# A change to a kernel

A Trainium2 kernel in Tile. Each change is traced through the code before it is run; then its result is given, and at the end why.

## The inputs

From the reference program:

~~~python
D_MODEL = 1024
BATCH = 1
SEQ = 1024
DEPTH = 2
GRID_W = 64
CTX_LEN = 256
N_MIXERS = 2
EPS = 1e-6
CHUNK = 128
A_WIDTH = 2 * D_MODEL
A_GROUPS = 8
A_GROUP_DIM = A_WIDTH // A_GROUPS
HEAD_DIM = 64
N_HEADS = D_MODEL // HEAD_DIM
N_KV_HEADS = 4
Q_PER_KV = N_HEADS // N_KV_HEADS
WINDOW = 128
BLOCK = 128
ROPE_THETA = 10000.0
N_FREQ = HEAD_DIM // 4
QKV_DIM = (N_HEADS + 2 * N_KV_HEADS) * HEAD_DIM
FFN_DIM = 2816
CONV_W = 3
N_LAYERS_A = (DEPTH + 1) // 2
N_LAYERS_B = DEPTH // 2
kernel_name = "hybrid_gmlp_swa_convglu_dit"
_drawn_inputs = setup_inputs
def setup_inputs(seed: int = 0) -> dict:
    key = jax.random.key(seed)
    ks = jax.random.split(key, 24)
    n = lambda k, shape: jax.random.normal(k, shape, jnp.float32)
    D, E, F = D_MODEL, A_WIDTH, FFN_DIM
    return {
        "x": n(ks[0], (BATCH, SEQ, D)),
        "c": n(ks[1], (BATCH, D)),
        "ctx": n(ks[2], (BATCH, CTX_LEN, D)),
        "c_ctx": n(ks[3], (D,)),
        "ada_w": n(ks[4], (DEPTH, D, 6 * D)) * (0.5 * D ** -0.5),
        "ada_b": n(ks[5], (DEPTH, 6 * D)) * 0.01,
        "norm_g": 1.0 + 0.05 * n(ks[6], (DEPTH, 4, D)),
        "a_w_in": n(ks[7], (N_LAYERS_A, D, 2 * E)) * D ** -0.5,
        "a_ln_g": 1.0 + 0.05 * n(ks[8], (N_LAYERS_A, E)),
        "a_ln_b": 0.02 * n(ks[9], (N_LAYERS_A, E)),
        "a_w_s": n(ks[10], (N_LAYERS_A, A_GROUPS, CHUNK, CHUNK)) * CHUNK ** -0.5,
        "a_b_s": 1.0 + 0.05 * n(ks[11], (N_LAYERS_A, A_GROUPS, CHUNK)),
        "a_w_out": n(ks[12], (N_LAYERS_A, E, D)) * E ** -0.5,
        "b_w_qkv": n(ks[13], (N_LAYERS_B, D, QKV_DIM)) * D ** -0.5,
        "b_b_qkv": 0.02 * n(ks[14], (N_LAYERS_B, QKV_DIM)),
        "b_sink": n(ks[15], (N_LAYERS_B, N_HEADS)),
        "b_w_o": n(ks[16], (N_LAYERS_B, N_HEADS * HEAD_DIM, D)) * (N_HEADS * HEAD_DIM) ** -0.5,
        "f_w_up": n(ks[17], (DEPTH, D, 2 * F)) * D ** -0.5,
        "f_conv_w": n(ks[18], (DEPTH, CONV_W, F)) * CONV_W ** -0.5,
        "f_conv_b": 0.02 * n(ks[19], (DEPTH, F)),
        "f_w_down": n(ks[20], (DEPTH, F, D)) * F ** -0.5,
    }
def setup_inputs(seed=0):
    import zlib
    import numpy as np
    out = dict(_drawn_inputs(seed))
    spreads = {}
    factors = {'a_ln_g': 5.141, 'a_ln_b': 8.0, 'a_b_s': 5.321, 'b_sink': 8.0, 'f_conv_b': 7.998}
    for name, (base, spread) in spreads.items():
        noise = np.random.default_rng([zlib.crc32(name.encode()), seed]).standard_normal(out[name].shape)
        drawn = base * np.exp(spread * noise) if base else spread * noise
        out[name] = __import__('jax').numpy.asarray(drawn.astype(out[name].dtype))
    for name, factor in factors.items():
        out[name] = (out[name] * factor).astype(out[name].dtype)
    return out
~~~

## The kernel

This version passes the check below. Parts that the changes do not touch are left out, as marked.

~~~python
from contextlib import ExitStack
import numpy as np
import concourse.bass as bass
import concourse.tile as tile
from concourse import mybir
from concourse.masks import make_identity
from concourse._compat import with_exitstack
F32 = mybir.dt.float32
F32R = mybir.dt.float32r
AF = mybir.ActivationFunctionType
ALU = mybir.AluOpType
P = 128
D = 1024
KD = D // P
SEQ = 1024
CTX = 256
E = 2048
FFN = 2816
NF = FFN // P
EPS = 1e-6
BIG = 1.0e30
HD = 64
NH = 16
NKV = 4
FB = 4
@with_exitstack
def hybrid_kernel(
    ctx: ExitStack,
    tc: tile.TileContext,
    x_in, c_in, ctx_in, cctx_in, ada_w, ada_b, norm_g, w_in, ln_g, ln_b, w_s, b_s,
    w_out, w_qkv, b_qkv, sink_in, w_o, w_up, conv_w, conv_b, w_down, rope, out,
):
    nc = tc.nc
    pins = set()
    class Engine:
        def __init__(self, eng, name):
            self.eng, self.name = eng, name
        def __getattr__(self, op):
            fn = getattr(self.eng, op)
            def call(*a, **kw):
                ins = fn(*a, **kw)
                if self.name in pins:
                    tc.keep_in_program_order(ins)
                return ins
            return call
    V, S, G, T = Engine(nc.vector, "V"), Engine(nc.scalar, "S"), Engine(nc.gpsimd, "G"), Engine(nc.tensor, "T")
    Q = Engine(nc.sync, "Q")
    const = ctx.enter_context(tc.tile_pool(name="const", bufs=1))
    sb = ctx.enter_context(tc.tile_pool(name="sb", bufs=1))
    ps = ctx.enter_context(tc.tile_pool(name="ps", bufs=1, space=bass.MemoryType.PSUM))
    dr = ctx.enter_context(tc.tile_pool(name="dr", bufs=1, space=bass.MemoryType.DRAM))
    uid = [0]
    def nm(s):
        uid[0] += 1
        return f"{s}_{uid[0]}"
    def t_raw():
        return sb.tile([P, 1024], F32, name=nm("raw"), tag="raw", bufs=3)
    def t_row(dt=F32, shape=(P, 1024)):
        return sb.tile(list(shape), dt, name=nm("row"), tag="row", bufs=7)
    def t_tmp(shape=(P, 648), dt=F32):
        return sb.tile(list(shape), dt, name=nm("tmp"), tag="tmp", bufs=8)
    def t_big(shape, dt=F32R):
        return sb.tile(list(shape), dt, name=nm("big"), tag="big", bufs=8)
    def t_act(shape=(P, 2, 644), dt=F32R):
        return sb.tile(list(shape), dt, name=nm("act"), tag="act", bufs=6)
    def t_y(shape=(P, 5, 1024), dt=F32):
        return sb.tile(list(shape), dt, name=nm("y"), tag="y", bufs=1)
    def t_acc():
        return sb.tile([P, 1024], F32, name=nm("acc"), tag="acc", bufs=2)
    def t_gate():
        return sb.tile([P, 1024], F32, name=nm("gate"), tag="gate", bufs=2)
    def t_sm(w=2):
        return sb.tile([P, w], F32, name=nm("sm"), tag="sm", bufs=24)
    def t_w(tag, dt=F32R, shape=(P, 1024)):
        return sb.tile(list(shape), dt, name=nm(tag), tag=tag, bufs=4)
    def psA(shape=(P, 2, 512)):
        return ps.tile(list(shape), F32, name=nm("psA"), tag="psA", bufs=2)
    def psB(shape=(P, 512)):
        return ps.tile(list(shape), F32, name=nm("psB"), tag="psB", bufs=4)
    def wsplit(dview, a):
        raw = t_raw()
        Q.dma_start(raw.rearrange("p (a b) -> p a b", a=a), dview)
        hi, lo = t_w("wh"), t_w("wl")
        S.copy(hi, raw)
        V.tensor_sub(lo, raw, hi)
        return hi.rearrange("p (a b) -> p a b", a=a), lo.rearrange("p (a b) -> p a b", a=a)
    def w_cols(w, col):
        return wsplit(w[:, col:col + P].rearrange("(k p) n -> p k n", p=P), KD)
    def w_rows(w, row, col):
        return wsplit(w[row:row + 2 * P, col:col + 512].rearrange("(k p) n -> p k n", p=P), 2)
    def mm3(p, wh, wl, xh, xl, first, last):
        T.matmul(p, wh, xh, start=first, stop=False)
        T.matmul(p, wh, xl, start=False, stop=False)
        T.matmul(p, wl, xh, start=False, stop=last)
    vec = lambda v: v.rearrange("(k p) -> k p", p=P)
    def load_rows(dviews):
        R = sum(v.shape[0] for v in dviews)
        rows = t_tmp((P, P))
        o = 0
        for v in dviews:
            Q.dma_start(rows[o:o + v.shape[0], :], v)
            o += v.shape[0]
        return rows, R
    def cols_of(rows, R, name, wide=False):
        p = psA((P, P)) if wide else psB((P, P))
        T.transpose(out=p[:, :R], in_=rows[:R, :], identity=ident[:R, :R])
        cols = const.tile([P, R], F32, name=name)
        V.tensor_copy(cols, p[:, :R])
        return cols
    ident = const.tile([P, P], F32, name="ident")
    make_identity(nc, ident)
    ones = const.tile([P, P], F32, name="ones")
    G.memset(ones, 1.0)
    mhalf = const.tile([P, 1], F32, name="mhalf")
    G.memset(mhalf, -0.5)
    mone = const.tile([P, 2], F32, name="mone")
    G.memset(mone, -1.0)
    rstT = const.tile([P, 96], F32, name="rstT")
    modc = const.tile([P, 8, 2, 8], F32, name="modc")
    crows, cR = load_rows([vec(c_in[0]), vec(cctx_in)])
    S.activation(crows[:cR, :], crows[:cR, :], AF.Silu)
    ccols = cols_of(crows, cR, "ccols")
    slots = {}
    def mod_cols(l, m, s):
        if (l, m) not in slots:
            slots[(l, m)] = len(slots)
        return modc[:, slots[(l, m)], s, :]
    def finish_cols(l, m, s, p, ks):
        dst = mod_cols(l, m, s)[:, ks]
        V.tensor_tensor(out=dst, in0=p, in1=abcols[:, 48 * l + 8 * m:48 * l + 8 * m + 8][:, ks], op=ALU.add)
        if m in (1, 4):
            o = 32 * l + (0 if m == 1 else 16)
            V.scalar_tensor_tensor(out=dst, in0=dst, scalar=1.0, in1=ngcols[:, o:o + 8][:, ks],
                                   op0=ALU.add, op1=ALU.mult)
    def ada_steps(l, m, streams):
        accs = [t_acc() for _ in streams]
        for k in range(KD):
            raw = t_raw()
            Q.dma_start(raw, ada_w[l, k * P:(k + 1) * P, m * D:(m + 1) * D])
            for s, acc in zip(streams, accs):
                cc = ccols[:, 8 * s + k:8 * s + k + 1]
                if k == 0:
                    V.tensor_scalar(out=acc, in0=raw, scalar1=cc, scalar2=None, op0=ALU.mult)
                else:
                    V.scalar_tensor_tensor(out=acc, in0=raw, scalar=cc, in1=acc, op0=ALU.mult, op1=ALU.add)
            yield
        if m in (2, 5):
            bb, ng = t_row(), t_row()
            Q.dma_start(bb, ada_b[l, m * D:(m + 1) * D].partition_broadcast(P))
            Q.dma_start(ng, norm_g[l, 1 if m == 2 else 3].partition_broadcast(P))
            for s, acc in zip(streams, accs):
                g = t_gate()
                for h in range(2):
                    hs = slice(h * 512, (h + 1) * 512)
                    p = psB()
                    T.matmul(p, ones, acc[:, hs], start=True, stop=True)
                    V.tensor_tensor(out=g[:, hs], in0=p, in1=bb[:, hs], op=ALU.add)
                V.tensor_tensor(out=g, in0=g, in1=ng, op=ALU.mult)
                gates[(l, m, s)] = g
        else:
            for s, acc in zip(streams, accs):
                if (l, m) == (0, 0):
                    p = psB()
                    for k in range(KD):
                        T.matmul(p[:, k:k + 1], acc[:, k * P:(k + 1) * P], ones[:, 0:1], start=True, stop=True)
                    finish_cols(l, m, s, p[:, 0:KD], slice(0, KD))
                    continue
                tot = t_sm(KD)
                for q in range(2):
                    p = psB((P, 4, P))
                    for k in range(4):
                        kk = 4 * q + k
                        T.transpose(out=p[:, k, :], in_=acc[:, kk * P:(kk + 1) * P], identity=ident)
                    V.tensor_reduce(out=tot[:, 4 * q:4 * q + 4], in_=p, op=ALU.add, axis=mybir.AxisListType.X)
                finish_cols(l, m, s, tot, slice(0, KD))
        yield
    gates = {}
    def chain(*gens):
        for g in gens:
            yield from g
    def step(gen, n=1):
        for _ in range(n):
            next(gen, None)
    xs = [None] + [dr.tile([10 * P, D], F32, name=f"xs{i}") for i in range(1, 4)]
    xT = [dr.tile([P, KD, 10 * P], F32, name=f"xT{i}") for i in range(4)]
    vscr = [dr.tile([5 * P, E], F32, name=f"vscr{i}") for i in range(2)]
    qscr = dr.tile([SEQ, 2 * D], F32, name="qscr")
    qraw = dr.tile([3, P, 512], F32, name="qraw")
    oscr = dr.tile([P, KD, 2, SEQ], F32, name="oscr")
    woscr = dr.tile([2, KD, P, 2, 512], F32, name="woscr")
    def src_row(stage, t):
        if stage == 0:
            return x_in[0, t * P:(t + 1) * P, :] if t < 8 else ctx_in[0, (t - 8) * P:(t - 7) * P, :]
        return xs[stage][t * P:(t + 1) * P, :]
    nrst = [0]
    def rstd_of(src):
        junk = t_tmp((P, 1024), mybir.dt.bfloat16)
        r = rstT[:, nrst[0]:nrst[0] + 1]
        nrst[0] += 1
        ss = t_sm(1)
        S.activation(junk, src, AF.Square, accum_out=ss)
        G.tensor_scalar(out=ss, in0=ss, scalar1=1.0 / D, scalar2=EPS, op0=ALU.mult, op1=ALU.add)
        G.tensor_tensor(out=r, in0=ss, in1=mhalf, op=ALU.pow)
        return r
    def normed(src, dst):
        r = rstd_of(src)
        G.tensor_scalar(out=dst, in0=src, scalar1=r, scalar2=0.0, op0=ALU.mult, op1=ALU.add)
    def flip(stage, t, xn, wide=False):
        xt = t_row(shape=(P, KD, P))
        pw = psA((P, KD, P)) if wide else None
        pq = [pw[:, 4 * q:4 * q + 4, :] if wide else psB((P, 4, P)) for q in range(2)]
        for k in range(KD):
            T.transpose(out=pq[k // 4][:, k % 4, :], in_=xn[:, k * P:(k + 1) * P], identity=ident)
        for q in range(2):
            S.copy(xt[:, 4 * q:4 * q + 4, :], pq[q])
        S.dma_start(xT[stage][:, :, t * P:(t + 1) * P], xt)
        return xt
    def hk(hb, z, k):
        if (z, k // 2) not in hb:
            hb[z, k // 2] = t_big((P, 2, 648))
        return hb[z, k // 2][:, k % 2, :]
    def build(hb, stage, l, mi, segs, zeros, W):
        tms = {}
        def load(k):
            tms[k] = t_tmp()
            for a, b in zeros:
                G.memset(tms[k][:, a:b], 0.0)
            for col, tok, n in segs:
                Q.dma_start(tms[k][:, col:col + n], xT[stage][:, k, tok:tok + n])
        load(0)
        load(1)
        yield
        for k in range(KD):
            if k + 2 < KD:
                load(k + 2)
            tm = tms.pop(k)
            for col, tok, n in segs:
                s = 0 if tok < SEQ else 1
                V.tensor_scalar(out=tm[:, col:col + n], in0=tm[:, col:col + n],
                                scalar1=mod_cols(l, mi + 1, s)[:, k:k + 1], scalar2=mod_cols(l, mi, s)[:, k:k + 1],
                                op0=ALU.mult, op1=ALU.add)
            S.copy(hk(hb, 0, k)[:, 0:W], tm[:, 0:W])
            V.tensor_sub(hk(hb, 1, k)[:, 0:W], tm[:, 0:W], hk(hb, 0, k)[:, 0:W])
            yield
    def halo(hb, xt, l, mi, c, col):
        tm = t_sm(KD)
        V.tensor_tensor(out=tm, in0=xt[:, :, c], in1=mod_cols(l, mi + 1, 0), op=ALU.mult)
        V.tensor_tensor(out=tm, in0=tm, in1=mod_cols(l, mi, 0), op=ALU.add)
        for q in range(KD // 2):
            V.tensor_copy(hb[0, q][:, :, col], tm[:, 2 * q:2 * q + 2])
            V.tensor_sub(hb[1, q][:, :, col], tm[:, 2 * q:2 * q + 2], hb[0, q][:, :, col])
    def up_cols(p, w, hb, c0, hw, halves=(0, 1)):
        wh, wl = w
        for k in range(KD):
            for i, (a, z) in enumerate(((wh, 0), (wh, 1), (wl, 0))):
                b = hk(hb, z, k)
                for h in halves:
                    T.matmul(p[:, h, :hw], a[:, k, :], b[:, c0 + h * hw:c0 + (h + 1) * hw],
                             start=(k == 0 and i == 0), stop=(k == KD - 1 and i == 2))
    def wo_steps():
        for k in range(KD):
            raw = t_raw()
            Q.dma_start(raw, w_o[0, k * P:(k + 1) * P, :])
            hi, lo = t_w("wh"), t_w("wl")
            S.copy(hi, raw)
            V.tensor_sub(lo, raw, hi)
            for z, (w, eng) in enumerate(((hi, S), (lo, G))):
                eng.dma_start(woscr[:, k, :, z, :].rearrange("h p n -> p h n"),
                              w.bitcast(F32).rearrange("p (h n) -> p h n", h=2))
            yield
    active, mode = [], {"wide": False}
    def tick():
        for gen in list(active):
            if next(gen, 1):
                active.remove(gen)
    def flushes(wide=False):
        while active:
            mode["wide"] = wide
            tick()
            mode["wide"] = False
            yield
    def final_norm(stage, t, y, gate):
        xr = t_row()
        r = rstT[:, nrst[0]:nrst[0] + 1]
        nrst[0] += 1
        halves = [slice(0, 512), slice(512, 1024)]
        part = EPS
        for h, hs in enumerate(halves):
            if h == 0:
                Q.dma_start(xr, src_row(stage, t))
            ss = t_sm(1)
            S.activation(t_tmp((P, 512), mybir.dt.bfloat16), y[:, hs], AF.Square, accum_out=ss)
            G.tensor_scalar(out=ss, in0=ss, scalar1=1.0 / D, scalar2=part, op0=ALU.mult, op1=ALU.add)
            part = ss
            if h == 1:
                G.tensor_tensor(out=r, in0=ss, in1=mhalf, op=ALU.pow)
            V.tensor_tensor(out=y[:, hs], in0=y[:, hs], in1=gate[:, hs], op=ALU.mult)
            yield 0
        for hs in halves:
            V.scalar_tensor_tensor(out=xr[:, hs], in0=y[:, hs], scalar=r, in1=xr[:, hs], op0=ALU.mult, op1=ALU.add)
            Q.dma_start(out[0, t * P:(t + 1) * P, hs], xr[:, hs])
    def post_norm(stage, t, y, gate, on_flip=None):
        xr = t_row()
        Q.dma_start(xr, src_row(stage, t))
        r = rstd_of(y)
        yield 0
        scaled = V.scalar_tensor_tensor(out=y, in0=y, scalar=r, in1=gate, op0=ALU.mult, op1=ALU.mult)
        if stage != 2:
            tc.keep_in_program_order(scaled)
        V.tensor_tensor(out=xr, in0=xr, in1=y, op=ALU.add)
        yield 0
        normed(xr, y)
        S.dma_start(xs[stage + 1][t * P:(t + 1) * P, :], xr)
        yield 0
        yield 0
        xt = flip(stage + 1, t, y, mode["wide"])
        if on_flip:
            on_flip(t, xt)
    def lazy_y():
        box = []
        def y():
            if not box:
                box.append(t_y())
            return box[0]
        return y
    def down_group(w, f0, nf, acts, joff, y, first, order, last=None, build=iter(()), mids=()):
        units = {}
        def get(h, u):
            if (h, u) not in units:
                n = min(2, nf - 2 * u)
                units[(h, u)] = w_rows(w, (f0 + 2 * u) * P, h * 512)
            return units[(h, u)]
        part = {}
        def mms(h, i, fs):
            if (h, i) not in part:
                part[(h, i)] = psB()
            j = joff[i]
            for f in fs:
                wh, wl = get(h, f // 2)
                ah, al = acts[f // 2]
                mm3(part[(h, i)], ah[:, f % 2, j:j + P], al[:, f % 2, j:j + P], wh[:, f % 2, :], wl[:, f % 2, :],
                    f == 0, f == nf - 1)
        def one(h, i, f0=0):
            mms(h, i, range(f0, nf))
            p = part.pop((h, i))
            yv = y()[:, i, h * 512:(h + 1) * 512]
            if first:
                S.copy(yv, p)
            else:
                V.tensor_tensor(out=yv, in0=p, in1=yv, op=ALU.add)
        lead = {i: nf - 2 for i in order[:3]} if last is not None else {}
        step(build)
        if mids:
            mids[0]()
            for i in lead:
                mms(0, i, range(2))
# ... lines 357 to 368 left out
    def finisher(stage, tiles, y, gate, order, final, on_flip=None):
        halfway = {}
        def last(h, i):
            t = tiles[i]
            if h == 0:
                if final:
                    halfway[i] = final_norm(stage, t, y()[:, i, :], gate(t))
                    next(halfway[i])
                return
            tick()
            pn = halfway[i] if final else post_norm(stage, t, y()[:, i, :], gate(t), on_flip)
            next(pn)
            active.append(pn)
        return last
    LAT, MIX = [0, 1, 2, 3, 4], [5, 6, 7, 8, 9]
# ... lines 384 to 388 left out
    class AdaBlock:
# ... lines 390 to 403 left out
        def accum(self, ks):
            for k in ks:
                cc = ccols[:, k:k + 1]
                if k == 0:
                    V.tensor_scalar(out=self.av, in0=self.rvs[k], scalar1=cc, scalar2=None, op0=ALU.mult)
                else:
                    V.scalar_tensor_tensor(out=self.av, in0=self.rvs[k], scalar=cc, in1=self.av,
                                           op0=ALU.mult, op1=ALU.add)
        def total(self):
            k0, nk = self.k0, self.nk
            p = pts[k0][:, 1, 256:256 + 2 * nk]
            for s in range(2):
                for n in range(nk):
                    T.matmul(p[:, s * nk + n:s * nk + n + 1], self.av[:, s, n * P:(n + 1) * P], ones[:, 0:1],
                             start=True, stop=True)
        def finish(self):
            k0, nk = self.k0, self.nk
            p = pts[k0][:, 1, 256:256 + 2 * nk]
            for s in (1, 0):
                finish_cols(0, s, 0, p[:, s * nk:(s + 1) * nk], slice(k0, k0 + nk))
    raws, w0, pts, tms = {}, {}, {}, {}
    def w_load(u, nb=0):
        raws[nb, u] = t_raw()
        Q.dma_start(raws[nb, u].rearrange("p (a b) -> p a b", a=2),
                    w_in[0][u * 256:u * 256 + 2 * P, E + nb * 512:E + nb * 512 + 512]
                    .rearrange("(k p) n -> p k n", p=P))
    def w_hi(u, nb=0):
        hi, lo = t_w("wh"), t_w("wl")
        w0[nb, u] = (hi.rearrange("p (a b) -> p a b", a=2), lo.rearrange("p (a b) -> p a b", a=2))
        S.copy(hi, raws[nb, u])
        raws[nb, u] = (raws[nb, u], hi, lo)
    def w_lo(u, nb=0):
        raw, hi, lo = raws.pop((nb, u))
        V.tensor_sub(lo, raw, hi)
    def flip_x(k):
        pts[k] = psA()
        for i in range(5):
            T.transpose(out=pts[k][:, i // 4, (i % 4) * P:(i % 4 + 1) * P], in_=xn0[:, i, k * P:(k + 1) * P],
                        identity=ident)
    def x_hi(k):
        pt, tm = pts[k], t_tmp()
        gg, sh = mod_cols(0, 1, 0)[:, k:k + 1], mod_cols(0, 0, 0)[:, k:k + 1]
        S.activation(tm[:, 0:512], pt[:, 0, :], AF.Identity, bias=sh, scale=gg)
        S.activation(tm[:, 512:640], pt[:, 1, 0:128], AF.Identity, bias=sh, scale=gg)
        S.copy(hk(hb0, 0, k)[:, 0:640], tm[:, 0:640])
        tms[k] = tm
    def x_lo(k):
        V.tensor_sub(hk(hb0, 1, k)[:, 0:640], tms[k][:, 0:640], hk(hb0, 0, k)[:, 0:640])
    def head_mm(k, part):
        wh, wl = w0[0, k // 2]
        a, b = ((0, 0), (0, 1), (1, 0))[part]
        for i in range(5):
            T.matmul(pl0[i], hk(hb0, b, k)[:, i * P:(i + 1) * P], (wh, wl)[a][:, k % 2, :],
                     start=(k == 0 and part == 0), stop=(k == KD - 1 and part == 2))
    def cols_in(rows, R, name):
        p = psA((P, P))[:, :R]
        T.transpose(out=p, in_=rows[:R, :], identity=ident[:R, :R])
        cl = const.tile([P, R], F32, name=name)
        V.tensor_copy(cl, p)
        return cl
# ... lines 464 to 475 left out
        V.tensor_scalar(out=xn0[:, i, :], in0=xn0[:, i, :], scalar1=r, scalar2=None, op0=ALU.mult)
# ... lines 477 to 569 left out
    def more_cols():
        lnr, lR = load_rows([vec(ln_g[0]), vec(ln_b[0]), conv_b.rearrange("l (k p) -> (l k) p", p=P)])
        cr = [load_rows([conv_w[l].rearrange("i (k p) -> (i k) p", p=P)]) for l in range(2)]
        yield
        lncols = cols_of(lnr, lR, "lncols", True)
        cols["lng"], cols["lnb"] = lncols[:, 0:16], lncols[:, 16:32]
        for l in range(2):
            cols["cb", l] = lncols[:, 32 + NF * l:32 + NF * (l + 1)]
            yield
            cols["cw", l] = cols_of(*cr[l], f"cwcols{l}", True)
    wsc = [t_row(F32R, (P, 4, 2, P)) for _ in range(2)]
    Bs = [t_row(shape=(P, 8, P)) for _ in range(2)]
    def prep_ws():
        wt = t_row()
        Q.dma_start(wt.rearrange("p (g q) -> p g q", g=8), w_s[0].rearrange("g p q -> p g q"))
        bb = t_row()
        Q.dma_start(bb, b_s[0].rearrange("g p -> (g p)").partition_broadcast(P))
        wst = t_row()
        yield
        p = psA((P, 8, P))
# ... lines 590 to 592 left out
        for q in range(2):
            wq = wst[:, 512 * q:512 * q + 512].rearrange("p (g q) -> p g q", g=4)
            S.copy(wsc[q][:, :, 0, :], wq)
            V.tensor_sub(wsc[q][:, :, 1, :], wq, wsc[q][:, :, 0, :])
        yield
        p = psA((P, 8, P))
        for q in range(2):
            T.matmul(p[:, 4 * q:4 * q + 4, :], ones, wst[:, 512 * q:512 * q + 512], start=True, stop=True)
        for f in range(16):
            V.scalar_tensor_tensor(out=Bs[f // 8][:, f % 8, :], in0=p[:, f // 2, :],
# ... lines 603 to 605 left out
    def gmlp(si, hb, tiles, gate, extra, between, pre_last, on_flip=None, head=None):
        order = list(range(5))
        st = const.tile([P, 5, 24], F32, name=nm("st"))
# ... lines 609 to 612 left out
        for nb in range(4):
# ... lines 614 to 616 left out
            for u in range(4 if nb or not head else 0):
                wh, wl = nxt
                if u < 3:
                    nxt = w_rows(w_in[0], (u + 1) * 256, E + nb * 512)
# ... lines 621 to 624 left out
                for k in range(2):
                    kk = 2 * u + k
                    for i in range(5):
                        hs = slice(i * P, (i + 1) * P)
                        mm3(pl[i], hk(hb, 0, kk)[:, hs], hk(hb, 1, kk)[:, hs], wh[:, k, :], wl[:, k, :], kk == 0, kk == KD - 1)
                step(between)
                if nb > 0:
                    step(extra)
            for i in range(5):
                vt = t_tmp((P, 512))
                S.activation(vt, pl[i], AF.Gelu_apprx_tanh)
                V.bn_stats(out=st[:, i, nb * 6:(nb + 1) * 6], in_=vt)
# ... lines 637 to 641 left out
        G.tensor_scalar(out=rs, in0=mv[:, :, 1], scalar1=EPS, scalar2=None, op0=ALU.add)
        G.tensor_tensor(out=rs, in0=rs, in1=mhalf.to_broadcast([P, 5]), op=ALU.pow)
        V.scalar_tensor_tensor(out=nmr, in0=mv[:, :, 0], scalar=-1.0, in1=rs, op0=ALU.mult, op1=ALU.mult)
# ... lines 645 to 647 left out
        def v_load(f):
            vs = t_row(shape=(P, 5, P))
            Q.dma_start(vs, vscr[si][:, f * P:(f + 1) * P].rearrange("(i p) c -> p i c", p=P))
            for i in range(5):
                G.tensor_scalar(out=vs[:, i, :], in0=vs[:, i, :], scalar1=rs[:, i:i + 1],
                                scalar2=nmr[:, i:i + 1], op0=ALU.mult, op1=ALU.add)
            vh, vl = t_tmp((P, 5, P), F32R), t_tmp((P, 5, P), F32R)
            S.copy(vh, vs)
            V.tensor_sub(vl, vs, vh)
            vn[f] = (vh, vl)
        def u_part(f):
            w = ws.pop(f)
            if f + 1 < 16:
                ws[f + 1] = w_cols(w_in[0], (f + 1) * P)
            pu = psA()
            up_cols(pu, w, hb, 0, 320)
            u = t_tmp((P, 2, 320))
            S.activation(u, pu[:, :, 0:320], AF.Gelu_apprx_tanh)
            us[f] = u.rearrange("p a b -> p (a b)")
        def s_part(f, wide=False):
            vh, vl = vn.pop(f)
            uf = us.pop(f)
# ... lines 670 to 676 left out
            for i in range(5):
                p = pq[i // 2][:, i % 2, :]
                T.matmul(p, vh[:, i, :], wc.rearrange("p a b -> p (a b)"), start=True, stop=False)
                T.matmul(p[:, 0:P], vl[:, i, :], wc[:, 0, :], start=False, stop=True)
            s = t_tmp((P, 5, P))
            Bf = Bs[f // 8][:, f % 8, :]
            lg = cols["lng"][:, f:f + 1]
# ... lines 684 to 694 left out
            ah, al = acts[f // 2]
            S.copy(ah[:, f % 2, 0:640], sf)
            V.tensor_sub(al[:, f % 2, 0:640], sf, ah[:, f % 2, 0:640])
        groups = [(0, 2), (2, 4), (6, 4), (10, 6)]
        def group(g, last=None, build=iter(()), mids=()):
            f0, n = groups[g]
            down_group(w_out[0], f0, n, [acts[m] for m in range(f0 // 2, (f0 + n) // 2)], joff, y, g == 0, order,
                       last, build, mids)
# ... lines 703 to 717 left out
        acts[7] = (t_act(), t_act())
        group(3, finisher(0, tiles, y, gate, order, False, on_flip), pre_last(),
              (lambda: s_part(14, True), lambda: s_part(15, True)))
    def ffn(l, stage, hb, W, nb, tiles, joff, gate, final, extra, pre_last, n_extra=1, first_f=None):
        hw, nbh = W // 2, 1 if nb <= 512 else 2
# ... lines 723 to 731 left out
        def ab(f, fi, acts):
# ... lines 733 to 743 left out
            else:
# ... lines 745 to 749 left out
                else:
                    wb = w_cols(w_up[l], FFN + f * P)
                    pb = psA()
                    up_cols(pb, wb, hb, 2, bw, halves)
            a = t_tmp()
            S.copy(a[:, 0:W].rearrange("p (a b) -> p a b", a=2), pa[:, :, 0:hw])
            cv = t_tmp()
            c = cv[:, 0:nb]
            G.tensor_scalar(out=c, in0=a[:, 2:2 + nb], scalar1=cw[:, NF + f:NF + f + 1],
# ... lines 759 to 768 left out
            ah, al = acts[-1]
            S.copy(ah[:, fi % 2, 0:nb], c)
            V.tensor_sub(al[:, fi % 2, 0:nb], c, ah[:, fi % 2, 0:nb])
        for gi, gn in enumerate(groups):
# ... lines 773 to 779 left out
            if gi < len(groups) - 1:
                pend.append(lambda f0=f0, gn=gn, acts=acts, gi=gi:
                            down_group(w_down[l], f0, gn, acts, joff, y, gi == 0, order))
        down_group(w_down[l], f0, gn, acts, joff, y, False, order,
                   finisher(stage, tiles, y, gate, order, final), pre_last())
    hold = {}
    def gate_of(l, m):
        return lambda t: gates[(l, m, 0 if t < 8 else 1)]
    def flip0():
        xr = {}
        for n in range(len(MIX) + 1):
            if n < len(MIX):
                xr[n] = t_row()
                Q.dma_start(xr[n], src_row(0, MIX[n]))
                normed(xr[n], xr[n])
            if n >= 1:
                flip(0, MIX[n - 1], xr[n - 1], True)
            yield
    def pre_b0():
        hold["h"] = {}
        return build(hold["h"], 0, 0, 0, [(0, 5 * P, 3 * P), (3 * P, SEQ, 256)], [], 640)
# ... lines 801 to 803 left out
    def pre_f0a():
        hold["h"] = {}
        return build(hold["h"], 1, 0, 3, [(2, 0, 640)], [(0, 2), (642, 644)], 644)
    def on5(t, xt):
        if t == 5:
            halo(hold["h"], xt, 0, 3, 0, 642)
    gmlp(1, hold["h"], MIX, gate_of(0, 2), chain(ada_steps(0, 3, (0, 1)), ada_steps(0, 4, (0, 1))),
         flushes(True), pre_f0a, on5)
    def pre_f0b():
        hold["h2"] = {}
        return build(hold["h2"], 1, 0, 3, [(1, 639, 385), (388, SEQ, 256)], [(0, 1), (386, 388), (644, 648)], 648)
    ffn_a = hold["h"]
    ffn(0, 1, ffn_a, 644, 640, LAT, [i * P for i in range(5)], gate_of(0, 5), False,
        chain(flushes(), ada_steps(0, 5, (0, 1)), ada_steps(1, 0, (0, 1))), pre_f0b)
    def pre_qa():
        hold["h"] = {}
        return build(hold["h"], 2, 1, 0, [(0, 0, 640)], [], 640)
    ffn(0, 1, hold["h2"], 648, 644, MIX, [0, 128, 256, 386, 514], gate_of(0, 5), False,
        chain(flushes(), ada_steps(1, 1, (0, 1)), ada_steps(1, 3, (0,)), ada_steps(1, 4, (0,)), wo_steps()), pre_qa, 2)
    rp = t_row(shape=(P, 8, P))
    Q.dma_start(rp, rope.rearrange("(t p) c -> p t c", p=P))
    bqk = t_row()
    Q.dma_start(bqk, b_qkv[0, 0:1024].partition_broadcast(P))
    bkv = t_tmp((P, 512))
    Q.dma_start(bkv, b_qkv[0, 1024:1536].partition_broadcast(P))
    kst = [t_act((P, 5, 256), F32) for _ in range(2)]
    def rope_apply(dst, src, t, nh, scaled):
        o = 64 if scaled else 0
        Sb = rp[:, t, o + 32:o + 64].unsqueeze(1).to_broadcast([P, nh, 32])
        sv = src.rearrange("p (h j d) -> p h j d", j=2, d=32)
        dv = dst.rearrange("p (h j d) -> p h j d", j=2, d=32)
        w1 = t_tmp((P, 2, nh, 32))
        G.tensor_tensor(out=w1[:, 0], in0=sv[:, :, 1, :], in1=Sb, op=ALU.mult)
        G.tensor_tensor(out=w1[:, 1], in0=sv[:, :, 0, :], in1=Sb, op=ALU.mult)
        Cc = rp[:, t, o:o + 32].unsqueeze(1).unsqueeze(1).to_broadcast([P, nh, 2, 32])
        V.tensor_tensor(out=dv, in0=sv, in1=Cc, op=ALU.mult)
        V.tensor_tensor(out=dv[:, :, 0, :], in0=dv[:, :, 0, :], in1=w1[:, 0], op=ALU.subtract)
        V.tensor_tensor(out=dv[:, :, 1, :], in0=dv[:, :, 1, :], in1=w1[:, 1], op=ALU.add)
    kdup = {}
    def prep_k(t, kd=None):
        if kd is None:
            kd = t_tmp((P, NKV, 2, HD))
        kv = kst[t // 5][:, t % 5, :].rearrange("p (h d) -> p h d", h=NKV)
        for j in range(2):
            G.tensor_copy(kd[:, :, j, :], kv)
        kdup[t] = kd
    def qkv_post(t, blk, w):
        if blk == 2:
            V.tensor_tensor(out=w, in0=w, in1=bkv, op=ALU.add)
            kd = kst[t // 5][:, t % 5, :]
            if t < 8:
                rope_apply(kd, w[:, 0:256], t, NKV, False)
            else:
                V.tensor_copy(kd, w[:, 0:256])
# ... lines 858 to 860 left out
            VV = hold["VV"]
            S.copy(VV[:, t, :, 0:HD], vv)
            V.tensor_sub(VV[:, t, :, HD:P], vv, VV[:, t, :, 0:HD])
            return
        V.tensor_tensor(out=w, in0=w, in1=bqk[:, blk * 512:(blk + 1) * 512], op=ALU.add)
        qo = t_tmp((P, 512))
        rope_apply(qo, w, t, 8, True)
        qv = qo.rearrange("p (h d) -> p h d", h=8)
        qq = t_row(F32R, (P, 8, 2, HD))
        S.copy(qq[:, :, 0, :], qv)
        V.tensor_sub(qq[:, :, 1, :], qv, qq[:, :, 0, :])
        stores.append(lambda: S.dma_start(qscr[t * P:(t + 1) * P, blk * 1024:(blk + 1) * 1024],
                                          qq.rearrange("p a b c -> p (a b c)").bitcast(F32)))
    posts, stores = [], []
    def run_post(n=1):
        for _ in range(n):
            old = list(stores)
            stores.clear()
            if posts:
                posts.pop(0)()
            for fn in old:
                fn()
    def qkv(hb, tiles, extra, after, park):
        blks = (2, 0, 1)
        nxt = w_rows(w_qkv[0], 0, 2 * 512)
        for bi, blk in enumerate(blks):
# ... lines 887 to 889 left out
            for u in range(4):
                wh, wl = nxt
                if u < 3:
                    nxt = w_rows(w_qkv[0], (u + 1) * 256, blk * 512)
                elif bi < 2:
                    nxt = w_rows(w_qkv[0], 0, blks[bi + 1] * 512)
                for k in range(2):
                    kk = 2 * u + k
                    for n, i in enumerate(idx):
                        hs = slice(i * P, (i + 1) * P)
                        mm3(pl[n], hk(hb, 0, kk)[:, hs], hk(hb, 1, kk)[:, hs], wh[:, k, :], wl[:, k, :],
                            kk == 0, kk == KD - 1)
                step(extra)
# ... lines 903 to 905 left out
            for n, i in enumerate(idx):
                if n % 2 == 0:
                    pair = t_act((P, 2, 512), F32)
                w = pair[:, n % 2, :]
                S.copy(w, pl[n])
                if park and bi == 2:
                    S.dma_start(qraw[tiles[i] - 5], w)
                else:
                    posts.append(lambda t=tiles[i], blk=blk, w=w: qkv_post(t, blk, w))
    g1gen = chain(flushes(True), ada_steps(1, 2, (0,)))
    geo = []
    for j in range(8):
        k0, k1 = max(j - 1, 0), min(j + 1, 7)
        geo.append((k0, list(range(k0, k1 + 1)) + [8, 9]))
    qrows, qst, at = {}, {}, {}
    KH, KL = {}, {}
    def q_load(j, b):
        qr = t_row()
        Q.dma_start(qr, qscr[j * P:(j + 1) * P, b * 1024:(b + 1) * 1024])
        qrows[(j, b)] = qr
    def q_prep(j, g):
        pq = psB((P, 4, P))
        qr = qrows[(j, g // 2)]
        for h in range(4):
            c = (4 * (g % 2) + h) * P
            T.transpose(out=pq[:, h, :], in_=qr[:, c:c + P], identity=ident)
        qs = t_tmp((P, 4, P), F32R)
        S.copy(qs, pq)
        qst[(j, g)] = qs
    def build_k(t):
        p = psB((P, NKV, P))
        kd = kdup.pop(t)
        cs = slice(t * P, (t + 1) * P)
        for g in range(NKV):
            T.transpose(out=p[:, g, :], in_=kd[:, g].rearrange("p a b -> p (a b)"), identity=ident)
        for g in range(NKV):
            S.copy(KH[g][:, cs], p[:, g, :])
            V.tensor_sub(KL[g][:, cs], p[:, g, :], KH[g][:, cs])
    def first_k(g):
        KH[g], KL[g] = t_big((P, 1280)), t_big((P, 1280))
        p = psA((P, 4, P))
        for n, t in enumerate((8, 9, 0, 1)):
            T.transpose(out=p[:, n, :], in_=kdup[t][:, g].rearrange("p a b -> p (a b)"), identity=ident)
        for n, c in ((0, 1024), (2, 0)):
            ks = KH[g][:, c:c + 2 * P].rearrange("p (a b) -> p a b", a=2)
            S.copy(ks, p[:, n:n + 2, :])
            V.tensor_sub(KL[g][:, c:c + 2 * P].rearrange("p (a b) -> p a b", a=2), p[:, n:n + 2, :], ks)
    hold["qb"] = {}
    qb_build = build(hold["qb"], 2, 1, 0, [(0, 5 * P, 3 * P), (3 * P, SEQ, 256)], [], 640)
    def after_a(bi, u):
        if bi == 0 and u == 3:
            step(g1gen, 3)
        if bi == 2:
            step(qb_build, 3 if u == 0 else 2)
# ... lines 960 to 977 left out
    maskw = const.tile([P, 640], F32, name="mask")
    G.memset(maskw, 0.0)
    mask = maskw[:, 256:640]
    G.affine_select(out=mask, in_=mask, compare_op=ALU.is_ge, fill=BIG, base=0,
                    pattern=[[1, 384]], channel_multiplier=-1)
    G.affine_select(out=mask, in_=mask, compare_op=ALU.is_ge, fill=BIG, base=256,
                    pattern=[[-1, 384]], channel_multiplier=1)
    NM = 24
    snk = const.tile([P, NH], F32, name="snk")
    Q.dma_start(snk, sink_in[0].partition_broadcast(P))
    nsnk = const.tile([P, NH], F32, name="nsnk")
    V.tensor_scalar(out=nsnk, in0=snk, scalar1=-1.0, scalar2=None, op0=ALU.mult)
    pairs = [(j, g, pr) for j in range(8) for g in range(4) for pr in range(2)]
    HEAD = 2
    def softmax(Pt, mx, es, dn, h0, NK):
        G.tensor_tensor(out=es, in0=snk[:, h0:h0 + 2], in1=mx[:, 0:2], op=ALU.add)
        for h in range(2):
            S.activation(Pt[h][:, 0:NK], Pt[h][:, 0:NK], AF.Exp, bias=mx[:, h:h + 1], scale=-1.0,
                         accum_out=dn[:, h:h + 1])
        S.activation(es, es, AF.Exp)
        G.tensor_tensor(out=dn, in0=dn, in1=es, op=ALU.add)
        G.tensor_tensor(out=dn, in0=dn, in1=mone, op=ALU.pow)
        for h in range(2):
            G.tensor_scalar(out=Pt[h][:, 0:NK], in0=Pt[h][:, 0:NK], scalar1=dn[:, h:h + 1], scalar2=0.0,
                            op0=ALU.mult, op1=ALU.add)
    def merged(j, g, pr):
        return 8 <= 8 * j + 2 * g + pr < NM
    def att_a(j, g, pr):
        k0, kts = geo[j]
        NL, NK = (len(kts) - 2) * P, len(kts) * P
# ... lines 1008 to 1010 left out
        mx, es, dn = t_sm(4), t_sm(2), t_sm(2)
        Pt = [t_tmp((P, 640)), t_w("wl", F32, (P, 640))]
        if merged(j, g, pr):
            for h in range(2):
                lh = qs[:, 2 * pr + h, :]
                sl = psA()
                for dst, c in ((sl[:, 0, 0:256], 1024), (sl[:, 0, 256:512], k0 * P), (sl[:, 1, 0:P], k0 * P + 256)):
                    n = dst.shape[-1]
                    T.matmul(dst, lh, KH[g][:, c:c + n], start=True, stop=False)
                    T.matmul(dst, lh, KL[g][:, c:c + n], start=False, stop=True)
                V.tensor_tensor_reduce(out=Pt[h][:, 0:NK], in0=sl.rearrange("p a b -> p (a b)")[:, 0:NK],
                                       in1=maskw[:, 0:NK], scale=1.0,
# ... lines 1023 to 1029 left out
        for h in range(2):
            lh = qs[:, 2 * pr + h, :]
            T.matmul(sl[:, h, 0:NL], lh, KH[g][:, k0 * P:k0 * P + NL], start=True, stop=False)
            T.matmul(sl[:, h, 0:NL], lh, KL[g][:, k0 * P:k0 * P + NL], start=False, stop=True)
            T.matmul(sc[:, h, :], lh, KH[g][:, 1024:1280], start=True, stop=False)
            T.matmul(sc[:, h, :], lh, KL[g][:, 1024:1280], start=False, stop=True)
        for h in range(2):
            V.tensor_tensor_reduce(out=Pt[h][:, 0:NL], in0=sl[:, h, 0:NL], in1=mk_, scale=1.0,
# ... lines 1038 to 1042 left out
        at[(j, g, pr)] = Pt
    qkv(hold["h"], LAT, g1gen, after_a, False)
    qkv(hold["qb"], MIX, g1gen, after_b, True)
    run_post(20)
    VV = hold["VV"]
    def att_b(j, g, pr):
# ... lines 1049 to 1051 left out
        for a in range(0, nk, 2):
            n = min(2, nk - a)
            pt = psB((P, 2, 2, P))
            for b in range(n):
                for h in range(2):
                    T.transpose(out=pt[:, b, h, :], in_=Pt[h][:, (a + b) * P:(a + b + 1) * P], identity=ident)
            S.copy(PTh[:, a:a + n], pt[:, 0:n])
            V.tensor_sub(PTl[:, a:a + n], pt[:, 0:n], PTh[:, a:a + n])
        at[(j, g, pr)] = (PTh, PTl)
    orow = {}
    def att_c(j, g, pr):
# ... lines 1063 to 1066 left out
        if j not in orow:
            orow[j] = t_row(shape=(P, KD, P))
        o = orow[j]
        PTh, PTl = at.pop((j, g, pr))
        po = psB((P, 2, P))
        for a in range(nk):
            lv = VV[:, kts[a], g, :]
            T.matmul(po, lv, PTh[:, a], start=(a == 0), stop=False)
            T.matmul(po, lv, PTl[:, a], start=False, stop=(a == nk - 1))
        ol = t_tmp((P, 2, P))
        S.copy(ol[0:HD], po[HD:P])
        for h in range(2):
            V.tensor_tensor(out=o[h * HD:(h + 1) * HD, 2 * g + pr, :], in0=po[0:HD, h, :], in1=ol[0:HD, h, :],
                            op=ALU.add)
        if g == 3 and pr == 1:
            oh, ol_ = t_row(F32R, (P, KD, P)), t_row(F32R, (P, KD, P))
            S.copy(oh, o)
            V.tensor_sub(ol_, o, oh)
            cs = slice(j * P, (j + 1) * P)
            S.dma_start(oscr[:, :, 0, cs], oh.bitcast(F32))
            Q.dma_start(oscr[:, :, 1, cs], ol_.bitcast(F32))
    def o_steps(tiles, small=False):
        nt = len(tiles)
        ys = [t_acc() if n < 2 else t_row() for n in range(nt)]
        kper = 2 if nt < 3 else 1
        cols0, wd = tiles[0] * P, nt * P
        wts, ocs = {}, {}
        def load(i):
            if i >= 2 * KD:
                return
            h, k = divmod(i, KD)
            w = t_row(F32R, (P, 2, 512)) if small else t_w("wh", F32R, (P, 2, 512))
            Q.dma_start(w.bitcast(F32), woscr[h, k])
            wts[i] = w
            if k % kper == 0:
                if small:
                    oc = t_row(F32R, (P, kper, 2, wd))
                else:
                    oc = sb.tile([P, kper, 2, wd], F32R, name=nm("oc"), tag="raw", bufs=3)
# ... lines 1106 to 1111 left out
        for h in range(2):
            pacc = [psB() for _ in range(nt)] if small else psA()
            for k in range(KD):
                load(h * KD + k + 2)
                w, oc = wts.pop(h * KD + k), ocs.pop(h * KD + k)
                for i in range(nt):
                    hs = slice(i * P, (i + 1) * P)
                    mm3(pacc[i] if small else pacc[:, i, :], oc[:, 0, hs], oc[:, 1, hs], w[:, 0], w[:, 1],
                        k == 0, k == KD - 1)
                yield
            for i in range(nt):
                S.copy(ys[i][:, h * 512:(h + 1) * 512], pacc[i] if small else pacc[:, i, :])
        for i in range(nt):
            active.append(post_norm(2, tiles[i], ys[i], gates[(1, 2, 0)], on_flip=on4))
            yield
    halos = []
    def on4(t, xt):
        if t == 4:
            halos.append(xt)
    LB, LC, LO = 2, 3, 2
# ... lines 1132 to 1134 left out
    def o_target(i):
        for a, b, lo, n in sched:
            if a <= i < b:
                return lo + n * (i - a + 1) // (b - a)
        return max([lo + n for a, b, lo, n in sched if b <= i], default=0)
    n_pairs = len(pairs)
    for i in range(n_pairs + LC):
# ... lines 1142 to 1180 left out
    def catch_up():
        while not halos:
            tick()
        halo(hold["f1a"], halos[0], 1, 3, 0, 514)
    def late():
        yield
        for n, _ in enumerate(o_steps([6, 7], small=True)):
            tick()
            if n % 2 == 1:
                yield
        yield from flushes()
    def pre_f1b():
        hold["h"] = {}
        return build(hold["h"], 3, 1, 3, [(1, 511, 513)], [(0, 1), (514, 516)], 516)
    ffn(1, 3, hold["f1a"], 516, 512, [0, 1, 2, 3], [i * P for i in range(4)], gate_of(1, 5), True,
        chain(late(), ada_steps(1, 5, (0,))), pre_f1b, 2,
        (*w_first, catch_up))
    ffn(1, 3, hold["h"], 516, 512, [4, 5, 6, 7], [i * P for i in range(4)], gate_of(1, 5), True,
        flushes(), lambda: iter(()))
    while active:
        tick()
_INS = ['x', 'c', 'ctx', 'c_ctx', 'ada_w', 'ada_b', 'norm_g', 'a_w_in', 'a_ln_g', 'a_ln_b', 'a_w_s', 'a_b_s',
        'a_w_out', 'b_w_qkv', 'b_b_qkv', 'b_sink', 'b_w_o', 'f_w_up', 'f_conv_w', 'f_conv_b', 'f_w_down']
_OUTS = [((1, 1024, 1024), 'float32')]
def _rope_table():
    n_freq = HD // 4
    pos = np.arange(SEQ)
    inv = (np.float32(10000.0) ** (-(np.arange(n_freq, dtype=np.float32) / np.float32(n_freq)))).astype(np.float32)
    row = (pos // 64).astype(np.float32)
    col = (pos % 64).astype(np.float32)
    ang = np.concatenate([row[:, None] * inv, col[:, None] * inv], axis=-1).astype(np.float32)
    cos, sin = np.cos(ang), np.sin(ang)
    sc = np.float32(-(HD ** -0.5))
    return np.ascontiguousarray(np.concatenate([cos, sin, cos * sc, sin * sc], axis=-1).astype(np.float32))
def kernel(**inputs):
# ... lines 1216 to 1219 left out
    from concourse.bass_utils import run_bass_kernel_spmd as _run
    nc = _bacc.Bacc("TRN2", target_bir_lowering=False, num_devices=1)
    arrays, args = {}, []
    data = {name: _np.ascontiguousarray(inputs[name]) for name in _INS}
    data["rope"] = _rope_table()
    for name in _INS + ["rope"]:
        a = data[name]
        arrays[f"in_{name}_dram"] = a
        args.append(nc.dram_tensor(f"in_{name}_dram", a.shape, _mybir.dt.from_np(a.dtype), kind="ExternalInput").ap())
    for i, (shape, dtype) in enumerate(_OUTS):
        dt = _mybir.dt.from_np(_np.dtype(dtype))
        args.append(nc.dram_tensor(f"out_{i}_dram", shape, dt, kind="ExternalOutput").ap())
# ... lines 1232 to 1237 left out
~~~

## The check

Each version is built for the chip and then run in the instruction-level simulator with its race detector on. The run must end, and the outputs must be finite and agree with the reference within bounds. A version can fail by a data race, a semaphore race, a deadlock, NaN or inf, wrong values, a read of memory that it has not written, or a refusal by the build. The simulator fills memory that was never written with NaN and refuses most reads of bytes that still belong to an earlier tile. Tile gives a tile its slot at its first write; tiles of one tag take their slots in the order in which the code first writes them, while other ready work may be reordered; a deadlock over slots is found when the kernel is built. The race detector takes semaphore waits and drains, with what follows from them, as order. Queue order serves between TensorE's matmuls and transposes, except in the row-tile case below; on another engine it does not order a compute instruction's write after an earlier compute instruction's read, whatever the distance. It also counts as data races, when nothing orders them, two engines on one PSUM bank and 32-partition quadrant, reads included; two matmuls from different row tiles of one tiling mode into one bank and quadrant; and two Pool instructions in which different Q7 cores both read or both write the same 16 partitions, the cores being counted from each operand's start partition. A wait on an engine's compute instruction covers its earlier compute instructions. Most reads of SBUF or PSUM bytes last written under another tensor's name are refused, padding included.

## Change 1, to the kernel above

~~~diff
--- before.py
+++ after.py
@@ -109,8 +109,11 @@
         return cols
     ident = const.tile([P, P], F32, name="ident")
     make_identity(nc, ident)
-    ones = const.tile([P, P], F32, name="ones")
-    G.memset(ones, 1.0)
+    ones_r = const.tile([P, P], F32R, name="ones")
+    ones_f = t_tmp((P, P))
+    G.memset(ones_f, 1.0)
+    S.copy(ones_r, ones_f)
+    ones = ones_r.bitcast(F32)
     mhalf = const.tile([P, 1], F32, name="mhalf")
     G.memset(mhalf, -0.5)
     mone = const.tile([P, 2], F32, name="mone")
@@ -150,10 +153,14 @@
             Q.dma_start(ng, norm_g[l, 1 if m == 2 else 3].partition_broadcast(P))
             for s, acc in zip(streams, accs):
                 g = t_gate()
+                hi, lo = t_row(F32R), t_row(F32R)
+                S.copy(hi, acc)
+                V.tensor_sub(lo, acc, hi)
                 for h in range(2):
                     hs = slice(h * 512, (h + 1) * 512)
                     p = psB()
-                    T.matmul(p, ones, acc[:, hs], start=True, stop=True)
+                    T.matmul(p, ones_r, hi[:, hs], start=True, stop=False)
+                    T.matmul(p, ones_r, lo[:, hs], start=False, stop=True)
                     V.tensor_tensor(out=g[:, hs], in0=p, in1=bb[:, hs], op=ALU.add)
                 V.tensor_tensor(out=g, in0=g, in1=ng, op=ALU.mult)
                 gates[(l, m, s)] = g
~~~

### Trace

1. Hunks in order.
 - Hunk 1: `ones` was an F32 constant filled by `G.memset`. It becomes `ones_r`, an F32R constant in pool `const` with the name "ones". It is filled by `S.copy(ones_r, ones_f)` from a `tmp` tile, and `ones = ones_r.bitcast(F32)` serves the old readers.
 - Hunk 2, in the `m in (2, 5)` branch of `ada_steps`: each stream now takes two more tiles of tag `row` (bufs=7), `hi` and `lo`, each [128, 1024] F32R. The single fp32 matmul per half becomes two F32R matmuls into the same `psB` tile.

2. Hunk 1, who writes what. `ones_f` is [128, 128] F32 from `t_tmp((P, P))`, and `G.memset(ones_f, 1.0)` covers all of it. `S.copy(ones_r, ones_f)` then covers all 128 columns of `ones_r`. Every reader of `ones` reads the same tile through a bitcast, as `w.bitcast(F32)` does in `wo_steps`. The value 1.0 is unchanged by rounding to F32R. The `tmp` slot of `ones_f` is free after that copy, so one of eight slots is used briefly. Constant space is unchanged: 512 bytes per partition as before. Nothing is unwritten here.

3. Old readers of `ones`. In the (0, 0) branch, `T.matmul(p[:, k:k + 1], acc[...], ones[:, 0:1], ...)` has both operands F32. In `prep_ws`, `T.matmul(p[:, 4 * q:4 * q + 4, :], ones, wst[...])` is also F32 on both sides. `AdaBlock.total` reads `ones[:, 0:1]` beside `self.av`; the allocation of `av` is left out, but the dtype that `ones` presents there has not changed. Legal.

4. Hunk 2, the arithmetic. Is the sum still right? `S.copy(hi, acc)` rounds and `V.tensor_sub(lo, acc, hi)` keeps the remainder, the same pattern as `wsplit`. With a weight of exactly ones, hi + lo summed over partitions reproduces the total about as well as the hi/lo splits elsewhere. The operands are F32R against F32R, N=512 and one bank. The first matmul has `start=True, stop=False` and the second `start=False, stop=True`. The Trainium skill's PSUM page says the first matmul of a group clears the written bits of its bank and quadrants and a following one without that flag adds where the bits are set. `p` has a bank of its own, so the group is intact, and the V read follows the second matmul. Values are fine.

5. Engines. `hi` is written by ScalarE, `lo` by VectorE, and both are read by TensorE. All are SBUF tiles whose dependencies Tile tracks. `tensor_sub` has two SBUF inputs, both starting at partition 0, so they share a quadrant. No race shows.

6. Slots of tag `row`, the demand of the new branch alone. `bb, ng = t_row(), t_row()` are written by two DMAs before the stream loop.
 - `bb` is last read by the final `V.tensor_tensor(out=g[:, hs], in0=p, in1=bb[:, hs], ...)` of the last stream.
 - `ng` is last read by the multiply after it.
 - `hi` lives until the h=1 matmul of its stream, and so does `lo`.
 
 With stream 0 in flight, four row tiles must be live together: `bb`, `ng`, `hi`, `lo`. Before the change it was two. The two streams do not add up, since stream 0's `hi` and `lo` can be released before stream 1's are written.

7. Which other row tiles live across that point? `wsc = [t_row(F32R, (P, 4, 2, P)) for _ in range(2)]` and `Bs = [t_row(shape=(P, 8, P)) for _ in range(2)]` take four slots. They are written once, in `prep_ws`. They are read by every `s_part`: `wc` comes from `wsc` (its selecting line is left out), and `Bf = Bs[f // 8][:, f % 8, :]`. That covers both `gmlp` calls, including `gmlp(1, ...)`. So four slots stay held from `prep_ws` until the last `s_part` of the second gmlp. `prep_ws` itself adds `wt`, `bb` and `wst`: at most 4 + 3 = 7, within the limit.

8. Is a gate for m=2, l=0 computed inside that span? `gate_of(0, 2)` reads `gates[(0, 2, s)]`, which only `ada_steps(0, 2, ...)` sets. The printed `gmlp(1, ...)` has extra = `chain(ada_steps(0, 3, ...), ada_steps(0, 4, ...))`, so (0, 2) is generated earlier, during the first gmlp or before it. The call of the first gmlp is in left-out lines 801 to 803, so the exact position is not shown.

9. What the printed lines say about that position. In `gmlp`, `step(extra)` runs only for nb 1 to 3, which gives 12 steps there; further steps would be in left-out places. `ada_steps` needs 8 accumulation yields, and the gate part runs on the 9th step. `step(between)` runs on the same trips and comes first. `prep_ws` must have written `wsc` and `Bs` before the first `s_part`, and it has only a few yields. If (0, 2) is first in `extra`, its gate part comes at nb=3, u=0, with `between` already advanced 9 times: enough for the three nexts or so of `more_cols` and then `prep_ws`. `pre_b0` also needs stream 1 columns of m 0 and 1, while `AdaBlock.finish` fills only stream 0. If those generators come first, the gate part falls even later, among the `s_part` calls. Both plausible orders put it after `prep_ws`.

10. The count at that point:
 - slots 1 to 4: `wsc[0]`, `wsc[1]`, `Bs[0]`, `Bs[1]`
 - slots 5 and 6: `bb`, `ng`
 - slot 7: `hi` of stream 0
 - `lo` needs an eighth.
 
 Before the change this was 6 of 7. What could free a slot for `lo`? `bb` needs its V add, which reads `p`, which needs the matmul of `lo`. `ng` comes after that. `hi` is read again at h=1, where `p` follows the h=0 matmuls in the code, and the h=0 pair includes `lo`. `wsc` and `Bs` wait for `s_part` calls of `gmlp(1, ...)`. Those are later in the code and need row tiles such as the `vs` of `v_load`, whose first writes come after that of `lo`. Every holder waits on `lo`, so the cycle closes.

11. Could `hi` be released early? Its h=1 matmul does not read `lo`'s h=0 half as data. Even with TensorE work reordered, though, the h=1 `hi` matmul opens a group in another `psB` tile and would have to overtake. The code writes `psB` tiles in order, and the `lo` matmul of h=0 is queued between them. If that overtaking did happen, `lo` could take the slot of `hi`. The instructions are traced with the h=0 `lo` matmul ahead, so this escape looks weak.

12. The remaining callers.
 - (0, 5) runs in the first ffn, after the last `s_part`, so four slots among the short-lived `xr` and `xt` tiles is fine.
 - (1, 2) runs beside `rp` and `bqk`: 2 + 4 = 6, and a `qq` tile drains through its store, which waits for no row slot.
 - (1, 5) comes after `late()` in its chain, when the `o_steps` tiles are finished.
 
 Only (0, 2) is over the limit.

13. Weighing. Arithmetic, PSUM grouping, dtypes and initial writes all hold. The one fault is the `row` tag: four long-lived tiles plus four from the gate branch against `bufs=7`, with `lo` waiting on tiles that its own matmul must release. The build's slot allocation should meet this before anything is simulated. The doubt is the unseen call of the first gmlp, which could place (0, 2) ahead of `prep_ws`. The forecast is a deadlock over slots.

Verdict before the run: it deadlocks (chance of passing: 14 in 100).

### Result

The version deadlocked.

~~~text
DeadlockException: Deadlock detected!
Tile wh_539_3437 (needed by I-3439, InstTensorCopy from kernel.py::41) is waiting for a slot of tag 'wh' of pool 'sb' (bufs=4); all of that tag's slots are held by wh_508_3244, wh_516_3292, wh_519_3316, wh_536_3425.
Tile raw_584_3647 (needed by I-3648, InstDMACopy from kernel.py::41) is waiting for a slot of tag 'raw' of pool 'sb' (bufs=3); all of that tag's slots are held by raw_538_3435, raw_541_3447, raw_576_3636.
Tile row_491_3185 (needed by I-3187, InstTensorTensor from kernel.py::41) is waiting for a slot of tag 'row' of pool 'sb' (bufs=7); all of that tag's slots are held by row_487_3179, row_488_3180, row_490_3184, row_84_525, row_85_526, row_86_527, row_87_528.
Tile tmp_521_3327 (needed by I-3328, InstDMACopy from kernel.py::41) is waiting for a slot of tag 'tmp' of pool 'sb' (bufs=8); all of that tag's slots are held by tmp_466_3048, tmp_474_3082, tmp_475_3083, tmp_478_3139, tmp_484_3171, tmp_485_3172, tmp_505_3231, tmp_514_3280.
If the tiles on a line above must be live at the same time, raise bufs= for their tag or give some of them another tag.
  line 1239, in kernel: with _tile.TileContext(nc) as tc:
~~~

## Trying a fix

Step 10 found it. `row_491` is `lo`; tag `row` (bufs=7) is held by `row_487` and `row_488` (`bb`, `ng`), `row_490` (`hi`) and `row_84` to `row_87` (`wsc`, `Bs`). If it stays in tag `row` at bufs=7, the split must fit one slot, so here each half shares one tile.

~~~diff
--- before.py
+++ after.py
@@ -154,12 +154,12 @@
             for s, acc in zip(streams, accs):
                 g = t_gate()
-                hi, lo = t_row(F32R), t_row(F32R)
-                S.copy(hi, acc)
-                V.tensor_sub(lo, acc, hi)
                 for h in range(2):
                     hs = slice(h * 512, (h + 1) * 512)
+                    hl = t_row(F32R, (P, 2, 512))
+                    S.copy(hl[:, 0, :], acc[:, hs])
+                    V.tensor_sub(hl[:, 1, :], acc[:, hs], hl[:, 0, :])
                     p = psB()
-                    T.matmul(p, ones_r, hi[:, hs], start=True, stop=False)
-                    T.matmul(p, ones_r, lo[:, hs], start=False, stop=True)
+                    T.matmul(p, ones_r, hl[:, 0, :], start=True, stop=False)
+                    T.matmul(p, ones_r, hl[:, 1, :], start=False, stop=True)
                     V.tensor_tensor(out=g[:, hs], in0=p, in1=bb[:, hs], op=ALU.add)
                 V.tensor_tensor(out=g, in0=g, in1=ng, op=ALU.mult)
~~~

Each `hl` fills one 4096-byte `row` slot, so the gate needs 4 + 2 + 1 = 7 of 7. The next half waits only for the two earlier matmuls, which need no later row tile. Values and PSUM groups are unchanged. The risk is a left-out row tile live beside the gate of (1, 2), or a fault that the deadlock hid; the seven printed holders leave no extra one at (0, 2), so passing is likely. Chance of passing: 86 in 100.

The patched version passed the check.

The pass confirms that one shared tile per half removes the deadlock; the patched version was not run on a chip. The patch cures the fault for the check and keeps the F32R split. At (0, 2) the count is exactly 7 of 7, so the next half's split waits for the earlier half's matmuls. The run does not give the count beside (1, 2), where row tiles may lie in left-out lines.

## Why change 1 failed

The rule is the check's: tiles of one tag are first written in code order, and a slot is freed only after its tile's last use, so when every slot of the tag is held, at least one holder must be able to release without the waiting tile. The build finds the case where none can. Before the change the gate branch wrote no row tile after `bb` and `ng`, so it peaked at 6 of 7 and its matmul waited for no further row slot.

On a chip. The build stops while the instructions are being ordered, so no program exists and nothing reaches a chip.

The trace in hindsight. The forecast was right, by the right cause, and step 10 decided it.

Step 9 is inexact: it says of `step(between)` that it "runs on the same trips". That call stands outside `if nb > 0`, so without a `head` it runs on 16 trips against 12 for `extra`; the counts agree only with a `head`, and the first gmlp's call is not printed.

Steps 8 and 9 placed (0, 2) after `prep_ws` partly by guess; the message settles that doubt, since four long-lived row tiles are held while the gate tiles wait. Step 11 is wrong that `lo` could take the slot of `hi` if the h=1 matmul overtook. The first write of `lo` is `V.tensor_sub(lo, acc, hi)`, the waiting InstTensorTensor of the message, and it reads all of `hi`, so no order of the matmuls frees `hi` before `lo` has a slot of its own. Step 12's "Only (0, 2) is over the limit" was not run with four row tiles in the branch: the patched version takes three.

To carry over. When an edit adds temporaries to a shared tag inside a generator that is interleaved with other work, add its peak of live tiles to the tiles of that tag which outlive the interleaving, and compare the sum with `bufs`.
